# A change to a kernel

A Trainium2 kernel in raw Bass. Each change is traced through the code before it is run; then its result is given, and at the end why.

## The inputs

From the reference program:

~~~python
D_MODEL = 1024
BATCH = 1
SEQ = 512
DEPTH = 1
CHUNK = 64
HEAD_DIM = 64
A_HEADS = 4
IDX_HEADS = 4
IDX_DIM = 64
TOPK_MAX = 256
A_QBLOCK = 64
B_HEADS = 4
B_PREV_CHUNKS = 8
B_REL_PAST = 256
B_REL_FUTURE = CHUNK - 1
B_REL_SIZE = B_REL_PAST + B_REL_FUTURE + 1
C_HEADS = 4
C_KV_HEADS = 2
WINDOW = 128
C_PREV_CHUNKS = WINDOW // CHUNK - 1
D_HEADS = 4
SB_QBLOCK = 128
T5_BUCKETS = 32
T5_MAX_DIST = 128
T5_HEADS = A_HEADS + C_HEADS
N_BRANCH = 4
BRANCH_WIDTH = 4 * HEAD_DIM
D_FF = -(-(8 * D_MODEL) // (3 * 256)) * 256
ALPHA = (2 * DEPTH) ** 0.25
BETA = (8 * DEPTH) ** -0.25
LN_EPS = 1e-5
NEG_INF = -1e30
IN_WIDTH = sum(IN_SIZES)
kernel_name = 'hybrid_chunk_streaming_block'
_drawn_inputs = setup_inputs
def setup_inputs(seed: int = 0) -> dict:
    key = jax.random.key(seed)
    ks = jax.random.split(key, 14)
    def nrm(k, shape, scale):
        return jax.random.normal(k, shape, jnp.float32) * scale
    return {
        'x': nrm(ks[0], (BATCH, SEQ, D_MODEL), 1.0),
        'w_in': nrm(ks[1], (DEPTH, D_MODEL, IN_WIDTH), D_MODEL ** -0.5),
        'rel_bias_b': nrm(ks[2], (DEPTH, B_REL_SIZE, B_HEADS), 0.5),
        'sinks_c': nrm(ks[3], (DEPTH, C_HEADS), 1.0),
        'w_branch': nrm(ks[4], (DEPTH, N_BRANCH, BRANCH_WIDTH, D_MODEL), BETA * BRANCH_WIDTH ** -0.5),
        'w_out': nrm(ks[5], (DEPTH, D_MODEL, D_MODEL), BETA * D_MODEL ** -0.5),
        'ln_mix_g': 1.0 + nrm(ks[6], (DEPTH, D_MODEL), 0.02),
        'ln_mix_b': nrm(ks[7], (DEPTH, D_MODEL), 0.02),
        'w_ffn_in': nrm(ks[8], (DEPTH, D_MODEL, 2 * D_FF), D_MODEL ** -0.5),
        'w_ffn_out': nrm(ks[9], (DEPTH, D_FF, D_MODEL), BETA * D_FF ** -0.5),
        'ln_ffn_g': 1.0 + nrm(ks[10], (DEPTH, D_MODEL), 0.02),
        'ln_ffn_b': nrm(ks[11], (DEPTH, D_MODEL), 0.02),
        't5_table': nrm(ks[12], (T5_BUCKETS, T5_HEADS), 0.5),
    }
def setup_inputs(seed=0):
    import zlib
    import numpy as np
    out = dict(_drawn_inputs(seed))
    spreads = {}
    factors = {'rel_bias_b': 5.977,
     'sinks_c': 22.656,
     'ln_mix_b': 2.751,
     'ln_ffn_g': 8.556,
     'ln_ffn_b': 8.278,
     't5_table': 3.354}
    for name, (base, spread) in spreads.items():
        noise = np.random.default_rng([zlib.crc32(name.encode()), seed]).standard_normal(out[name].shape)
        drawn = base * np.exp(spread * noise) if base else spread * noise
        out[name] = jnp.asarray(drawn.astype(out[name].dtype))
    for name, factor in factors.items():
        out[name] = (out[name] * factor).astype(out[name].dtype)
    return out
~~~

## The kernel

This version passes the check below. Parts that the changes do not touch are left out, as marked.

~~~python
from contextlib import ExitStack
import concourse.bass as bass
from concourse import mybir
SEQ, D_MODEL = 512, 1024
P = 128
HEAD = 64
HEADS = 4
D_FF = 2816
ALPHA = 2.0 ** 0.25
LN_EPS = 1e-5
TOPK = 128
NEG = -1e30
# ... lines 13 to 18 left out
KT = D_MODEL // P
TOK = SEQ // P
CHUNK_COLS = 2048
CW = CHUNK_COLS // KT
FT = D_FF // P
PAIRS = D_FF // CW
# ... lines 25 to 37 left out
PIECES = [(k, k + 1) for k in range(KT - 2)] + [(KT - 2, KT)]
VALUE_PIECES = [(0, 1), (1, 2), (2, 4), (4, KT)]
VALUES_AT = {k: i for i, (k, _) in enumerate(VALUE_PIECES)}
OUT0 = N_SLOTS
# ... lines 42 to 47 stand in the diff
         + [("A", h, s) for h, s in enumerate((24, 25, 26, 29))])
UNIT_AT = {s: n for n, (kind, _, s) in enumerate(UNITS) if kind != "I"}
ROUNDS = {5: 7, 6: 2, 7: 6, 8: 1, 9: 6, 10: 1, 11: 6, 13: 1, 14: 1, 15: 2, 16: 2, 17: 1, 18: 2, 19: 3, 20: 3, 21: 3,
          22: 1}
assert sum(ROUNDS.values()) == 3 * (TOPK // 8)
MASK_SLOT = 22
HALF = [slice(0, SEQ // 2), slice(SEQ // 2, SEQ)]
# ... lines 55 to 82 left out
    return sum(banks_of(k) for k, _, _ in UNITS[:n])
def stage2_banks_before(n):
    return sum(banks_of(k) for k, _, _ in UNITS[:n] if k != "I")
# ... lines 86 to 106 left out
    return next(i for i, (_, w) in enumerate(SLOTS) if w == what)
def layer_program(nc, stream, xT, x, t5T, relR, sinks, g1c, b1c, g1, b1, g2, b2, out):
    f32, f32r, bf16 = mybir.dt.float32, mybir.dt.float32r, mybir.dt.bfloat16
    ACT, ALU, AX = mybir.ActivationFunctionType, mybir.AluOpType, mybir.AxisListType
    K = 1024
    base = -(-nc.sbuf_base // 32) * 32
    def at(name, offset, shape, dt):
        return nc.alloc_sbuf_tensor_at(name, shape, dt, offset=base + int(offset))
    x_hi = at("x_hi", 0, [P, KT, SEQ], f32r)
    x_lo = at("x_lo", 16 * K, [P, KT, SEQ], f32r)
    raw = at("raw", 32 * K, [P, 2, CHUNK_COLS], f32)
    w_all = at("w_all", 48 * K, [P, 6, CHUNK_COLS], f32r)
    w_hi, w_lo = w_all[:, 0:2], w_all[:, 2:4]
    R = 80 * K
# ... lines 121 to 123 left out
    def parts_of(c):
        return (early_hi, early_lo) if home(c) is None else (w_hi[:, home(c)], w_lo[:, home(c)])
# ... lines 126 to 138 left out
    pT_hi = at("pT_hi", R + 78 * K, [P, 1280], f32r)
    pT_lo, v_odd, o_sum = {}, {}, {}
    for kinds, first, summed in (("D", R + 88 * K, R + 95 * K), ("B", R + 28 * K, R + 46 * K), ("CA", R + 61 * K, R + 46 * K)):
        for kind in kinds:
            pT_lo[kind] = at(f"pT_lo_{kind}", first, [P, 1280], f32r)
            v_odd[kind] = at(f"v_stack_{kind}1", first + 5 * K, [P, TOK, P], f32r)
            o_sum[kind] = at(f"o_sum_{kind}", summed, [P, SEQ], f32)
    sel = at("sel", R + 83 * K, [P, 1280], f32)
    y_hi = at("y_hi", R + 38 * K, [P, KT, SEQ], f32r)
# ... lines 148 to 153 stand in the diff
    o_hi = at("o_hi", R + 104 * K, [P, 2, 2, SEQ], f32r)
    o_lo = at("o_lo", R + 112 * K, [P, 2, 2, SEQ], f32r)
    vec_t5 = at("vec_t5", R + 104 * K, [2 * HEADS, 640], f32)
    vec_rel = at("vec_rel", R + 107 * K, [HEADS, 640], f32)
    t5_sb = at("t5_sb", R + 110 * K, [2 * HEADS, 32], f32)
    rel_sb = at("rel_sb", R + 111 * K, [HEADS, REL_PAST + REL_FUTURE + 1], f32)
# ... lines 160 to 165 stand in the diff
    ident = at("ident", M, [P, P], f32)
    ident_bf = at("ident_bf", M + 512, [P, P], bf16)
    not_causal = at("not_causal", M + 768, [P, P], bf16)
# ... lines 169 to 172 left out
    for kinds, even_first, odd in (("ID", R + 36 * K, R + 98 * K), ("B", R + 36 * K, R + 22 * K),
                                   ("CA", R + 8 * K, R + 10 * K)):
        for kind in kinds:
# ... lines 176 to 205 left out
    log_var = tiny("log_var", 13, [P, TOK])
    part_mean = tiny("part_mean", 14, [P, 1])
    offset = tiny("offset", 15, [P, 2])
# ... lines 209 to 214 stand in the diff
        banks = [ctx.enter_context(nc.psum_tensor(f"bank{i}", [P, 512], f32)) for i in range(8)]
        prod, score, obank = banks[0:4], banks[4:7], banks[7]
        def sem(name):
            return ctx.enter_context(nc.semaphore(name))
        raw_loaded = [sem("raw_loaded_even"), sem("raw_loaded_odd")]
# ... lines 220 to 234 left out
        hi_ready, lo_ready = sem("hi_ready"), sem("lo_ready")
        out_chunk_done, ffn_chunk_done, merged = sem("out_chunk_done"), sem("ffn_chunk_done"), sem("merged")
# ... lines 237 to 251 left out
        x1_hi_ready, x1_lo_ready, x1_scaled = sem("x1_hi_ready"), sem("x1_lo_ready"), sem("x1_scaled")
        gate_done, up_done = sem("gate_done"), sem("up_done")
        tanh_ready, gated, hidden_ready, h_hi_ready, h_lo_ready = (
            sem("tanh_ready"), sem("gated"), sem("hidden_ready"), sem("h_hi_ready"), sem("h_lo_ready"))
        ffn_done, out_ready, norm_half_ready = sem("ffn_done"), sem("out_ready"), sem("norm_half_ready")
        gain_ready, fin_half_ready = sem("gain_ready"), sem("fin_half_ready")
        end_hi_ready, end_lo_ready = sem("end_hi_ready"), sem("end_lo_ready")
# ... lines 259 to 264 stand in the diff
            if kind == "C":
                return t[:, h % 2], t[:, 2], HEAD * (h // 2)
            if kind == "I":
                return t[:, h // 2], t[:, 2], HEAD * (h % 2)
            return t[:, h // 2], t[:, 2 + h // 2], HEAD * (h % 2)
        def stack_rows(kind, h):
            row = head_rows(kind, h)[2]
            return slice(row, row + HEAD), slice(HEAD - row, 2 * HEAD - row)
# ... lines 273 to 278 left out
            return v_odd[UNITS[n][0]] if n % 2 else v_even
        def bias_keys(kind, h, width):
            return bias[kind][:, h, 0:width][:, ::-1]
# ... lines 282 to 291 stand in the diff
            if c < OUT0:
                eng.wait_ge(tile_done, TILE0[c + 1])
            elif c < FIN0 - 1:
                eng.wait_ge(out_chunk_done, c - OUT0 + 1)
            elif c == FIN0 - 1:
                eng.wait_ge(mix_done, 2 * TOK)
            elif c < FOUT0:
                eng.wait_ge((gate_done, up_done)[(c - FIN0) % 2], 2 * ((c - FIN0) // 2 + 1))
            else:
                eng.wait_ge(ffn_chunk_done, c - FOUT0 + 1)
        def load_values(eng, i):
            k, end = VALUE_PIECES[i]
            eng.dma_start(by_tile(raw, 0)[:, k:end, 0:CVW],
                          stream[0].rearrange("p (k n) -> p k n", k=KT)[:, k:end, 0:CVW]).then_inc(values_loaded[i], 16)
        def values_of(w, i):
            k, end = VALUE_PIECES[i]
            return by_tile(w, 0)[:, k:end, 0:P]
        def third_piece(w, i):
            k, end = VALUE_PIECES[i]
            return w[:, CW * k:CW * end]
        @block.sync
        def _(sp):
            def load_third(i):
                done = third_loaded[i] if i < len(third_loaded) else raw_loaded[0]
                sp.dma_start(third_piece(early_raw, i), third_piece(stream[2], i)).then_inc(done, 16)
            sp.dma_start(xraw[:, 0:1, :], xT[:, 0:1, :]).then_inc(x_loaded[0], 16)
            for i, (k, end) in enumerate(PIECES):
                s = slice(CW * k, CW * end)
                if i and k in VALUES_AT:
                    load_values(sp, VALUES_AT[k])
                sp.dma_start(raw[:, 1, s], stream[1, :, s]).then_inc(first_loaded[i], 16)
                if i:
                    sp.dma_start(xraw[:, k:end, :], xT[:, k:end, :]).then_inc(x_loaded[i], 16)
                if k in VALUES_AT:
# ... lines 326 to 335 stand in the diff
            sp.wait_ge(out_ready, TOK)
            sp.dma_start(out[P * (TOK - 1):, 0:512], result[:, TOK - 1, 0:512]).then_inc(stored, 16)
            sp.wait_ge(out_ready, TOK + 2)
            sp.dma_start(out[P * (TOK - 1):, 768:], result[:, TOK - 1, 768:]).then_inc(stored, 16)
            sp.wait_ge(stored, 16 * (TOK + 2))
        @block.gpsimd
        def _(pool):
            steps = [0]
            def step(ins):
                steps[0] += 1
                ins.then_inc(pool_step, 1)
            def step_wait():
                pool.wait_ge(pool_step, steps[0])
# ... lines 349 to 353 left out
            step_wait()
# ... lines 355 to 367 left out
            lo = -(SEQ - 1)
            for a, b, bucket in t5_ranges(lo, P):
                first, end = VL - (b - lo), VL - (a - lo)
# ... lines 371 to 378 left out
            step_wait()
# ... lines 380 to 382 left out
            for tile, row, width in ((bias["B"], 2 * HEADS, 512), (bias["C"], HEADS, 256), (bias["A"], 0, 512)):
                first = vec_dram.offset + row * VL + 1
                pool.dma_start(tile[:], bass.AP(vec_dram.tensor, first, [[1, P], [VL, HEADS], [1, width]])).then_inc(bias_loaded, 16)
# ... lines 386 to 392 left out
            pool.dma_start(resid[:], x.rearrange("(t p) n -> p t n", p=P)).then_inc(resid_loaded, 16)
            wait_used(pool, N_SLOTS - 1)
            pool.dma_start(ln_g[:], bass.AP(g1.tensor, g1.offset, [[0, P], [1, D_MODEL]])).then_inc(ln1_loaded, 16)
            pool.dma_start(ln_b[:], bass.AP(b1.tensor, b1.offset, [[0, P], [1, D_MODEL]])).then_inc(ln1_loaded, 16)
            pool.wait_ge(ln1_loaded, 32)
            def root(tok):
                pool.wait_ge(squares_ready, tok + 1)
                pool.tensor_scalar(var_eps[:, tok:tok + 1], squares[:, tok:tok + 1], 1.0 / D_MODEL, LN_EPS, ALU.mult,
                                   ALU.add).then_inc(var_ready, 1)
                pool.wait_ge(var_ready, tok + 1)
# ... lines 403 to 413 stand in the diff
            def step(ins):
                steps[0] += 1
                ins.then_inc(act_step, 1)
            def step_wait():
                act.wait_ge(act_step, steps[0])
            def high(c):
                s = c % 2
                act.wait_ge(raw_loaded[s], 16 * (c // 2))
                wait_used(act, {PAIR + 1: 2, PAIR + 2: PAIR - 1}.get(c, c - 2))
                act.activation(parts_of(c)[0], raw[:, s, :], ACT.Copy).then_inc(hi_ready, 1)
            def empty_tile(c, j):
# ... lines 425 to 428 left out
                if kind == "G":
                    branch, quarter = what
                    if what == SLOTS[-1][1]:
                        act.activation(probs[:, 512 * j:512 * (j + 1)], src[:], ACT.Tanh, scale=0.5).then_inc(act_emptied, 1)
# ... lines 433 to 553 left out
            for i, (k, end) in enumerate(PIECES):
# ... lines 555 to 564 left out
                copy = act.activation(w_hi[:, 1, s], raw[:, 1, s], ACT.Copy)
# ... lines 566 to 632 left out
            def norm(tok, width=D_MODEL):
                act.wait_ge(rstd_ready, tok + 1)
                v = resid[:, tok, 0:width]
                act.activation(v, v, ACT.Identity, scale=rstd[:, tok:tok + 1], bias=shift[:, tok:tok + 1]).then_inc(norm_ready, 1)
# ... lines 637 to 642 left out
            def x1_high(half, first, end):
                for k in range(first, end):
                    act.wait_ge(x1t_ready, KT * half + k + 1)
                    act.activation(x_hi[:, k, HALF[half]], x1t[:, k, HALF[half]], ACT.Copy).then_inc(x1_hi_ready, 1)
# ... lines 647 to 652 left out
            high(FIN0)
# ... lines 654 to 656 left out
            high(FIN0 + 1)
            norm(3, D_MODEL // 2)
            def high_of(c, s, loads, used, count):
# ... lines 660 to 666 stand in the diff
                    high_of(FIN0 + 1 + 2 * p, (FIN0 + 1) % 2, p + (FIN0 + 1) // 2, up_done, 2 * p)
                for j in range(2):
                    act.wait_ge(gate_done, 2 * p + (j + 1))
# ... lines 670 to 689 stand in the diff
                step_wait()
                act.activation(rstd[:, one], log_var[:, one], ACT.Exp, scale=-0.5).then_inc(root_ready, 1)
            act.wait_ge(consts_ready, 1)
# ... lines 693 to 714 left out
        def _(dve):
            steps = [0]
            def step(ins):
                steps[0] += 1
                ins.then_inc(dve_step, 1)
            def step_wait():
                dve.wait_ge(dve_step, steps[0])
            def low(c, s=None):
                hi, lo = parts_of(c) if s is None else (w_hi[:, 1 - s], w_lo[:, 1 - s])
                s = c % 2 if s is None else s
                dve.wait_ge(hi_ready, c)
                dve.tensor_tensor(lo, raw[:, s, :], hi.bitcast(f32), ALU.subtract).then_inc(lo_ready, 1)
# ... lines 727 to 760 left out
            def index_unit(n):
                h = UNITS[n][1]
                dve.wait_ge(cvw_ready, 1)
                for b, r in enumerate((3, 2, 1)):
# ... lines 765 to 770 left out
                    else:
                        dve.wait_ge(index_used, 3 * (h - 1) + b + 1)
                        ins = dve.scalar_tensor_tensor(sel[:, s], probs[:, s], weight, sel[:, s], ALU.mult, ALU.add)
                    ins.then_inc(index_used, 1)
                if h == HEADS - 1:
                    dve.wait_ge(index_used, 3 * HEADS)
                    for b, r in enumerate((3, 2, 1)):
                        end = b * 512 + P * (r + 1)
# ... lines 779 to 881 left out
            for i, (k, end) in enumerate(PIECES):
# ... lines 883 to 901 left out
                part = dve.tensor_tensor(w_lo[:, 1, s], raw[:, 1, s], w_hi[:, 1, s].bitcast(f32), ALU.subtract)
# ... lines 903 to 911 left out
            for t in range(1, N_SLOTS):
# ... lines 913 to 980 left out
                if t == MASK_SLOT:
                    for b, r in enumerate((3, 2, 1)):
                        s = slice(b * 512, b * 512 + P * (r + 1))
                        last = dve.tensor_scalar(sel[:, s], sel[:, s], TAKEN / 2, NEG * UNSCALE, ALU.is_gt, ALU.mult)
                    step(last)
                    step_wait()
            for k in range(EARLY):
                y_low(k)
            for k in range(EARLY, KT):
                late_gate(k)
# ... lines 991 to 1001 stand in the diff
                                  ALU.add, ALU.mult).then_inc(mean_ready, 1)
            def refine(n, tok):
                one = slice(tok, tok + 1)
                if n:
                    if tok == TOK - 1:
                        dve.wait_ge(rest_var_ready, 2)
                        step(dve.tensor_tensor(var_eps[:, one], rest_var[:], offset[:, 0:1], ALU.subtract))
# ... lines 1009 to 1011 left out
                    step_wait()
                dve.wait_ge(root_ready, TOK * n + tok + 1)
                step(dve.scalar_tensor_tensor(newton[:, one], rstd[:, one], var_eps[:, one], rstd[:, one], ALU.mult, ALU.mult))
                step_wait()
                if n:
                    dve.scalar_tensor_tensor(rstd[:, one], newton[:, one], -3.0, rstd[:, one], ALU.add,
                                             ALU.mult).then_inc(rstd_ready, 1)
                    return
                step(dve.tensor_scalar(newton[:, one], newton[:, one], -0.5, 1.5, ALU.mult, ALU.add))
                step_wait()
                step(dve.tensor_tensor(rstd[:, one], rstd[:, one], newton[:, one], ALU.mult))
                step_wait()
                dve.tensor_tensor(shift[:, one], neg_mean[:, one], rstd[:, one], ALU.mult).then_inc(rstd_ready, 1)
            dve.wait_ge(resid_loaded, 16)
            def x1_turned(half):
                for k in range(KT):
                    dve.wait_ge(turned, 4 * half + k // 2 + 1)
                    first = SEQ // 2 * (k % 2)
                    dve.tensor_scalar(x1t[:, k, HALF[half]], banks[4 * half + k // 2][:, first:first + SEQ // 2], g1_col[:, k:k + 1],
                                      b1_col[:, k:k + 1], ALU.mult, ALU.add).then_inc(x1t_ready, 1)
            def x1_low(half, first, end):
                for k in range(first, end):
                    dve.wait_ge(x1_hi_ready, KT * half + k + 1)
                    dve.tensor_tensor(x_lo[:, k, HALF[half]], x1t[:, k, HALF[half]], x_hi[:, k, HALF[half]].bitcast(f32),
                                      ALU.subtract).then_inc(x1_lo_ready, 1)
# ... lines 1037 to 1046 left out
            dve.wait_ge(hi_ready, FIN0)
            for half in range(2):
                if half:
                    row_means(mix_done, 3)
                s = slice(CHUNK_COLS // 2 * half, CHUNK_COLS // 2 * (half + 1))
                dve.tensor_tensor(w_lo[:, 1 - fin, s], raw[:, fin, s], w_hi[:, 1 - fin, s].bitcast(f32),
                                  ALU.subtract).then_inc(lo_ready if half else fin_half_ready, 1)
            x1_low(0, KT // 2, KT)
            refine(0, TOK - 1)
# ... lines 1056 to 1062 stand in the diff
                    x1_low(1, 0, KT)
                for j in range(2):
# ... lines 1065 to 1070 stand in the diff
                        scale_rows(tok)
                for j in range(2):
                    dve.wait_ge(up_done, 2 * p + (j + 1))
# ... lines 1074 to 1079 stand in the diff
                                      h_hi[:, bass.ds(2 * p + j, 1), :].bitcast(f32), ALU.subtract).then_inc(h_lo_ready, 1)
            def scale_rows(tok):
                if tok == 0:
                    dve.wait_ge(turned, KT)
                    dve.wait_ge(ln1_loaded, 32)
                step(dve.tensor_tensor(resid[:, tok, :], resid[:, tok, :], ln_g[:], ALU.mult))
# ... lines 1086 to 1098 stand in the diff
                                              ALU.add, ALU.mult))
            def finish(tok, s=slice(0, D_MODEL)):
                dve.wait_ge(rstd_ready, TOK + tok + 1)
                step_wait()
                dve.scalar_tensor_tensor(result[:, tok, s], result[:, tok, s], rstd[:, tok:tok + 1], ln_b[:, s],
                                         ALU.mult, ALU.add).then_inc(out_ready, 1)
# ... lines 1105 to 1117 stand in the diff
            last = slice(TOK - 1, TOK)
            step(end_sum(0))
            step_wait()
            dve.tensor_scalar(part_mean[:], sums[:, 0, last], -2.0 / D_MODEL, None, ALU.mult).then_inc(part_mean_ready, 1)
# ... lines 1122 to 1124 left out
            dve.tensor_scalar(neg_mean[:, last], sums[:, 0, last], sums[:, 1, last], -1.0 / D_MODEL,
                              ALU.add, ALU.mult).then_inc(mean_ready, 1)
            dve.wait_ge(mean_ready, 2 * TOK)
            dve.wait_ge(part_squares_ready, 1)
            dve.tensor_scalar(offset[:, 1:2], part_squares[:, 0:1], 1.0 / D_MODEL, LN_EPS, ALU.mult, ALU.add).then_inc(part_var_ready, 1)
# ... lines 1130 to 1134 left out
        def _(pe):
            PARTS = ((0, 0), (0, 1), (1, 0))
# ... lines 1137 to 1156 left out
            def first_chunks():
                tiles = ([columns(0, 0, P, CW)] + [columns(1, P * j, P, CW) for j in range(2)]
                         + [columns(None, P * j, P, CW) for j in range(2)])
                homes = [*prod, score[2]]
# ... lines 1161 to 1249 left out
            def unit_scores(n):
# ... lines 1251 to 1263 left out
                for tiles in order:
                    for r in tiles:
                        b, col, k0, width = score_place(kind, r)
# ... lines 1267 to 1277 left out
            def unit_stage2(n):
# ... lines 1279 to 1284 left out
                for bank_keys in order:
                    for kb in bank_keys:
                        b, col, q0, width = key_place(kind, kb)
                        for r in range(q0 // P, (q0 + width) // P):
                            pb, pcol, k0, _ = score_place(kind, r)
                            p0 = pb * 512 + pcol + P * kb - k0
                            c0 = col + P * r - q0
# ... lines 1292 to 1336 left out
            def turn(half):
# ... lines 1338 to 1348 left out
            def last_chunks_by_tokens(tile, c0, n_chunks, chunk_signal, done, left_ready):
                pe.wait_ge(lo_ready, c0 + n_chunks - 2)
                pe.wait_ge(left_ready, 2 * n_chunks)
                for tok in range(TOK):
# ... lines 1353 to 1356 left out
                    if tok == TOK - 1:
                        ins.then_inc(chunk_signal, 1)
                    order = [(half, kk) for half in range(2) for kk in range(2)]
                    if tok == 0:
                        order = [(half, kk) for kk in range(2) for half in range(2)]
                    for half, kk in order:
                        if tok == 0 and half == 0:
                            pe.wait_ge(end_lo_ready, kk + 1)
                        for n in range(len(PARTS)):
# ... lines 1366 to 1383 stand in the diff
                                    ins = tile(j, tok, kk, n, half)
                    ins.then_inc(chunk_signal, 1)
                if before_last is None:
                    last_chunks_by_tokens(tile, c0, n_chunks, chunk_signal, done, left_ready)
                    return
                for j, tok in [(0, 0), (0, 1), (1, 0), (1, 1), (0, 2), (1, 2), (0, 3), (1, 3)]:
                    j += n_chunks - 2
                    if tok == 0:
                        pe.wait_ge(lo_ready, c0 + j)
                        pe.wait_ge(left_ready, 2 * j + 2)
                    if j == n_chunks - 2 and tok == TOK - 1:
                        before_last()
                    for half in range(2):
                        for kk in range(2):
                            for n in range(len(PARTS)):
                                ins = tile(j, tok, kk, n, half)
                        if j == n_chunks - 1:
                            ins.then_inc(done, 1)
                    if j == n_chunks - 2 and tok == TOK - 1:
                        ins.then_inc(chunk_signal, 1)
            pe.wait_ge(dve_emptied, EMPTIED_BY.count("dve"))
            pe.wait_ge(probsT_ready, stage2_banks_before(len(UNITS)))
            pe.wait_ge(o_lo_ready, HEADS * len(BRANCH_ORDER))
            rows_product(OUT0, KT // 2, (y_hi, y_lo), out_chunk_done, mix_done, y_lo_ready,
                         lambda: pe.wait_ge(act_emptied, EMPTIED_BY.count("act")), lambda: turn(0))
            def x1_tiles(which, half, tiles=(0, 1)):
                w = [columns(home(FIN0 + which), P * j, P, CW) for j in range(2)]
                early, late = range(KT // 2), range(KT // 2, KT)
                steps = ([(0, 0, k) for k in range(KT)] + [(0, 1, k) for k in early] + [(1, 0, k) for k in range(KT)]
                         + [(0, 1, k) for k in late])
                for n, (a, b, k) in enumerate(steps):
                    pe.wait_ge(x1_lo_ready if b else x1_hi_ready, KT * half + k + 1)
                    if n == 0:
                        pe.wait_ge(hi_ready, FIN0 + which)
                    if n == KT + KT // 2:
                        if which == 0 and half == 0:
                            pe.wait_ge(fin_half_ready, 1)
                        else:
                            pe.wait_ge(lo_ready, FIN0 + which)
                    if n == 2 * KT and which == 0 and half == 0:
                        pe.wait_ge(lo_ready, FIN0)
                    for j in tiles:
                        if n == 0 and half == 0:
                            pe.wait_ge(x1t_ready, 2 * (2 * which + j + 1))
                        ins = pe.matmul(banks[2 * which + j][:, HALF[half]], w[j][a](k), (x_hi, x_lo)[b][:, k, HALF[half]],
# ... lines 1429 to 1435 stand in the diff
                    x1_tiles(1, 0, (0,))
                    x1_tiles(0, 1)
                    x1_tiles(1, 1, (0,))
                    products(banks[3][:], columns(home(FIN0 + 1), P, P, CW), x_all, range(KT)).then_inc(up_done, 1)
                    return
                for which, signal, freed in ((0, gate_done, gated), (1, up_done, hidden_ready)):
                    pe.wait_ge(lo_ready, 2 * p + (FIN0 + which))
                    for j in range(2):
                        if not early:
                            pe.wait_ge(freed, 2 * p + (j - 3))
# ... lines 1446 to 1454 stand in the diff
def kernel(**inputs):
    import numpy as np
    import concourse.bacc as bacc
# ... lines 1458 to 1461 left out
    every = slice(None)
# ... lines 1463 to 1466 left out
    stream = np.zeros((N_CHUNKS, P, CHUNK_COLS), np.float32)
    for c, (kind, what) in enumerate(SLOTS):
# ... lines 1469 to 1507 left out
~~~

## The check

Each version is built for the chip and then run in the instruction-level simulator with its race detector on. The run must end, and the outputs must be finite and agree with the reference within bounds. A version can fail by a data race, a semaphore race, a deadlock, NaN or inf, wrong values, a read of memory that it has not written, or a refusal by the build. The simulator fills memory that was never written with NaN and refuses most reads of bytes that still belong to an earlier tile.

## Change 1, to the kernel above

~~~diff
--- before.py
+++ after.py
@@ -42,6 +42,14 @@
 FIN0 = OUT0 + 4
 FOUT0 = FIN0 + 2 * PAIRS
 N_CHUNKS = FOUT0 + FT // 2
+BLOCKED = 8
+N_LOADS = N_CHUNKS + BLOCKED
+PLAIN0 = FOUT0 + 2 * BLOCKED
+FIRST_PASS = ((2, 1, (4, 5)), (1, 0, (6, 7)), (0, 3, (0, 1)), (3, 2, (2, 3)))
+SECOND_PASS = ((0, 0, (4, 5)), (2, 2, (6, 7)), (1, 1, (0, 1)))
+ADDS = ((0, 0, 0, 1, True), (1, 0, 0, 1, False), (1, 1, 1, 1, True), (2, 0, 0, 1, False), (2, 1, 0, 1, True),
+        (3, 0, 0, -1, False), (3, 0, 1, 1, True),
+        (4, 1, 0, 1, False), (4, 1, 1, -1, False), (5, 0, 1, 1, False), (5, 1, 1, 1, False), (6, 1, 1, 1, False))
 INDEX_SLOT = 3
 UNITS = ([("I", h, INDEX_SLOT + h // 2) for h in range(4)] + [("D", h, 6 + 2 * h) for h in range(4)]
          + [("B", h, 13 + h) for h in range(4)] + [("C", h, 18 + i) for i, h in enumerate((0, 2, 1, 3))]
@@ -148,6 +156,15 @@
     y_lo = at("y_lo", R + 54 * K, [P, KT, SEQ], f32r)
     h_hi = at("h_hi", R, [P, FT, SEQ], f32r)
     h_lo = at("h_lo", R + 44 * K, [P, FT, SEQ], f32r)
+    h_hi4 = at("h_hi4", R, [P, 2 * FT, 256], f32r)
+    h_lo4 = at("h_lo4", R + 44 * K, [P, 2 * FT, 256], f32r)
+    mixed = at("mixed", R + 80 * K, [P, 5, 256], f32)
+    g_hi = at("g_hi", R + 85 * K, [P, 3, 256], f32r)
+    g_lo = at("g_lo", R + 116 * K, [P, 3, 256], f32r)
+    g_back = at("g_back", 0, [P, 5, 2, 3, 256], f32r)
+    spare = at("spare", R + 112 * K, [P, CHUNK_COLS], f32)
+    kept = [at(f"kept{i}", R + 4 * K * j + 44 * K * lo, [P, 2, 512], f32)
+            for i, (j, lo) in enumerate(((3, 0), (3, 1), (4, 0), (4, 1), (5, 0), (5, 1), (6, 0)))]
     xraw = at("xraw", R + 88 * K, [P, KT, SEQ], f32)
     gates = at("gates", R + 88 * K, [P, KT, SEQ], f32)
     resid = at("resid", R + 88 * K, [P, TOK, D_MODEL], f32)
@@ -160,6 +177,7 @@
     ln_g = at("ln_g", R + 104 * K, [P, D_MODEL], f32)
     ln_b = at("ln_b", R + 108 * K, [P, D_MODEL], f32)
     swi = at("swi", R + 112 * K, [P, 2, SEQ], f32)
+    swi4 = at("swi4", R + 112 * K, [P, 4, 256], f32)
     result = at("result", 32 * K, [P, TOK, D_MODEL], f32)
     x1t = at("x1t", R + 72 * K, [P, KT, SEQ], f32)
     M = R + 120 * K
@@ -209,6 +227,7 @@
     part_squares = tiny("part_squares", 16, [P, 2])
     rest_var = tiny("rest_var", 17, [P, 1])
     VL = SEQ + P
+    g_dram = nc.dram_tensor("second_pass_lefts", (2 * BLOCKED, P, 3, 256), f32r, kind="Internal").ap()
     vec_dram = nc.dram_tensor("bias_vectors", (3 * HEADS, VL), f32, kind="Internal").ap()
     ctx = ExitStack()
     with ctx:
@@ -259,6 +278,10 @@
         part_mean_ready, end_sum_ready = sem("part_mean_ready"), sem("end_sum_ready")
         part_squares_ready, rest_var_ready = sem("part_squares_ready"), sem("rest_var_ready")
         part_var_ready = sem("part_var_ready")
+        spare_loaded, sums_ready = sem("spare_loaded"), sem("sums_ready")
+        mixed_ready, g_hi_ready, g_lo_ready, g_stored = sem("mixed_ready"), sem("g_hi_ready"), sem("g_lo_ready"), sem("g_stored")
+        g_loaded = [sem(f"g_loaded{j}") for j in range(BLOCKED)]
+        part_done, part_taken = sem("part_done"), sem("part_taken")
         block = ctx.enter_context(nc.Block())
         def head_rows(kind, h):
             t = qk[kind]
@@ -282,10 +305,24 @@
         def ffn_pairs(eng, pair):
             pair(0, 0, first=True, early=True)
             pair(1, 1, early=True)
-            with eng.Fori(2, PAIRS - 1, 2) as p:
+            with eng.Fori(2, BLOCKED, 2) as p:
                 pair(p, 0)
                 pair(p + 1, 1)
-            pair(PAIRS - 1, 0)
+            for p in range(BLOCKED, PAIRS):
+                pair(p, p % 2, plain=True)
+        def raw_of(q):
+            if q < 2:
+                return raw[:, 1 - q], raw_loaded[1 - q], 16 * ((FOUT0 + q) // 2)
+            i, turn = (1, 0, 2)[(q - 2) % 3], (q - 2) // 3
+            if i == 2:
+                return spare, spare_loaded, 16 * (turn + 1)
+            return raw[:, i], raw_loaded[i], 16 * ((FOUT0 + 1 - i) // 2 + turn + 1)
+        def width_of(q):
+            return 1536 if BLOCKED <= q < 2 * BLOCKED else CHUNK_COLS
+        def g_parts(j):
+            if j < 5:
+                return g_back[:, j, 0], g_back[:, j, 1]
+            return h_hi4[:, 4 * (j - 5):4 * (j - 5) + 3, :], h_lo4[:, 4 * (j - 5):4 * (j - 5) + 3, :]
         def by_tile(w, s):
             return w[:, s, :].rearrange("p (k n) -> p k n", k=KT)
         def wait_used(eng, c):
@@ -326,10 +363,17 @@
                     load_third(VALUES_AT[k])
             sp.wait_ge(lo_ready, 1)
             sp.dma_start(raw[:, 1, :], stream[3]).then_inc(raw_loaded[1], 16)
-            with sp.Fori(4, N_CHUNKS - 1, 2) as c:
+            with sp.Fori(4, FOUT0 + 1, 2) as c:
                 for j in range(2):
                     sp.wait_ge(lo_ready, c - 2 + j)
                     sp.dma_start(raw[:, j, :], stream[bass.ds(c + j, 1)].rearrange("a p n -> p (a n)")).then_inc(raw_loaded[j], 16)
+            for q in range(1, N_LOADS - FOUT0):
+                place, loaded, _ = raw_of(q)
+                if q == 4:
+                    sp.wait_ge(h_lo_ready, FT)
+                else:
+                    sp.wait_ge(lo_ready, FOUT0 + q - (2 if q < 4 else 3))
+                sp.dma_start(place[:], stream[FOUT0 + q - (BLOCKED if q >= BLOCKED else 0)]).then_inc(loaded, 16)
             for tok in range(TOK - 1):
                 sp.wait_ge(out_ready, tok + 1)
                 sp.dma_start(out[tok * P:(tok + 1) * P, :], result[:, tok, :]).then_inc(stored, 16)
@@ -403,11 +447,25 @@
                 pool.tensor_tensor(rstd[:, tok:tok + 1], var_eps[:, tok:tok + 1], minus_half[:], ALU.pow).then_inc(root_ready, 1)
             for tok in range(TOK):
                 root(tok)
+            def store_lefts(p):
+                pool.wait_ge(g_lo_ready, p + 1)
+                for i, part in enumerate((g_hi, g_lo)):
+                    pool.dma_start(g_dram[2 * p + i], part[:]).then_inc(g_stored, 16)
+            store_lefts(0)
             pool.wait_ge(x1_scaled, TOK)
             pool.dma_start(ln_g[:], bass.AP(g2.tensor, g2.offset, [[0, P], [1, D_MODEL]])).then_inc(ln2_loaded, 16)
             pool.dma_start(ln_b[:], bass.AP(b2.tensor, b2.offset, [[0, P], [1, D_MODEL]])).then_inc(ln2_loaded, 16)
             pool.wait_ge(ln2_loaded, 32)
             pool.tensor_scalar(ln_g[:], ln_g[:], -0.5, 1.0, ALU.mult, ALU.mult).then_inc(gain_ready, 1)
+            for p in range(1, BLOCKED):
+                store_lefts(p)
+            pool.wait_ge(g_stored, 32 * BLOCKED)
+            pool.wait_ge(up_done, FT)
+            for j in range(BLOCKED):
+                if j >= 5:
+                    pool.wait_ge(ffn_chunk_done, j - 4)
+                for i, part in enumerate(g_parts(j)):
+                    pool.dma_start(part, g_dram[2 * j + i]).then_inc(g_loaded[j], 16)
         @block.scalar
         def _(act):
             steps = [0]
@@ -660,7 +718,7 @@
                 act.wait_ge(raw_loaded[s], loads * 16)
                 act.wait_ge(used, count)
                 act.activation(w_hi[:, 1 - s, :], raw[:, s, :], ACT.Copy).then_inc(hi_ready, 1)
-            def ffn_pair(p, parity, first=False, early=False):
+            def ffn_pair(p, parity, first=False, early=False, plain=False):
                 if first:
                     x1_high(1, 0, KT)
                 else:
@@ -670,20 +728,52 @@
                     if not first:
                         act.wait_ge(h_lo_ready, 2 * p + (j - 1))
                     act.activation(swi[:, j, :], banks[4 * parity + j][:], ACT.Tanh, scale=0.5).then_inc(tanh_ready, 1)
+                if plain and p == PAIRS - 1:
+                    act.wait_ge(sums_ready, 1)
                 high_of(FIN0 + 2 + 2 * p, FIN0 % 2, p + (FIN0 + 2) // 2, gate_done, 2 * p + 2)
+                if not plain:
+                    act.wait_ge(hidden_ready, 2 * p + 2)
+                    act.wait_ge(mixed_ready, p + 1)
+                    act.activation(h_hi4[:, bass.ds(4 * p, 3), :], mixed[:, 0:3, :], ACT.Copy)
+                    act.activation(h_hi4[:, bass.ds(4 * p + 3, 1), :], swi4[:, 3:4, :], ACT.Copy).then_inc(h_hi_ready, 2)
+                    if not first:
+                        act.wait_ge(g_stored, 32 * p)
+                    act.activation(g_hi[:, 0:2, :], mixed[:, 3:5, :], ACT.Copy)
+                    act.activation(g_hi[:, 2:3, :], swi4[:, 0:1, :], ACT.Copy).then_inc(g_hi_ready, 1)
+                    return
                 for j in range(2):
                     act.wait_ge(hidden_ready, 2 * p + (j + 1))
                     act.activation(h_hi[:, bass.ds(2 * p + j, 1), :], swi[:, j:j + 1, :], ACT.Copy).then_inc(h_hi_ready, 1)
             ffn_pairs(act, ffn_pair)
             act.preload_act_table_set("natural_log_exp_and_others")
-            for c in range(FOUT0, N_CHUNKS - 2):
-                high(c + 1)
-            end = (N_CHUNKS - 1) % 2
-            act.wait_ge(raw_loaded[end], 16 * ((N_CHUNKS - 1) // 2))
-            wait_used(act, N_CHUNKS - 3)
+            def take(first, homes):
+                for i, pair in enumerate(homes):
+                    if i < len(homes) - 1:
+                        act.wait_ge(part_done, first + i + 1 - (first > 0))
+                    else:
+                        act.wait_ge(ffn_chunk_done, BLOCKED * (1 + (first > 0)))
+                    for a in range(2):
+                        copy = act.activation(kept[first + i][:, a, :], banks[pair[a]][:], ACT.Copy)
+                    copy.then_inc(part_taken, 1)
+            for q in range(1, N_LOADS - FOUT0 - 1):
+                place, loaded, count = raw_of(q)
+                if q < 2 * BLOCKED:
+                    act.wait_ge(sums_ready, q + 1)
+                else:
+                    act.wait_ge(loaded, count)
+                wait_used(act, FOUT0 + q - 2)
+                s = slice(0, width_of(q))
+                act.activation(parts_of(FOUT0 + q)[0][:, s], place[:, s], ACT.Copy).then_inc(hi_ready, 1)
+                if q == BLOCKED:
+                    take(0, [pair for _, _, pair in FIRST_PASS])
+                if q == 2 * BLOCKED:
+                    take(len(FIRST_PASS), [pair for _, _, pair in SECOND_PASS])
+            place, loaded, count = raw_of(N_LOADS - 1 - FOUT0)
+            act.wait_ge(loaded, count)
+            wait_used(act, N_LOADS - 3)
             for kk in range(2):
                 s = slice(D_MODEL * kk, D_MODEL * (kk + 1))
-                act.activation(w_hi[:, 1 - end, s], raw[:, end, s], ACT.Copy).then_inc(end_hi_ready, 1)
+                act.activation(parts_of(N_LOADS - 1)[0][:, s], place[:, s], ACT.Copy).then_inc(end_hi_ready, 1)
             def root(tok, value, scale, bias):
                 one = slice(tok, tok + 1)
                 step(act.activation(log_var[:, one], value, ACT.Ln, scale=scale, bias=bias))
@@ -991,11 +1081,11 @@
                 y_low(k)
             for c in range(OUT0, FIN0 - 1):
                 low(c + 1)
-            def row_means(done, tok):
+            def row_means(done, tok, scale=ALPHA):
                 for half in range(2):
                     dve.wait_ge(done, 2 * tok + half + 1)
                     v = resid[:, tok, 512 * half:512 * (half + 1)]
-                    step(dve.scalar_tensor_tensor(v, v, ALPHA, banks[2 * tok + half][:], ALU.mult, ALU.add,
+                    step(dve.scalar_tensor_tensor(v, v, scale, banks[2 * tok + half][:], ALU.mult, ALU.add,
                                                   accum_out=sums[:, half, tok:tok + 1]))
                 step_wait()
                 dve.tensor_scalar(neg_mean[:, tok:tok + 1], sums[:, 0, tok:tok + 1], sums[:, 1, tok:tok + 1], -1.0 / D_MODEL,
@@ -1056,7 +1146,21 @@
             dve.wait_ge(rstd_ready, TOK)
             v = resid[:, TOK - 1, D_MODEL // 2:]
             dve.tensor_scalar(v, v, rstd[:, TOK - 1:TOK], shift[:, TOK - 1:TOK], ALU.mult, ALU.add).then_inc(norm_half_ready, 1)
-            def ffn_pair(p, parity, first=False, early=False):
+            def block_sums(q):
+                place, loaded, count = raw_of(q)
+                w11, w12, w21, w22 = [place[:, 512 * i:512 * (i + 1)] for i in range(4)]
+                dve.wait_ge(loaded, count)
+                if q < BLOCKED:
+                    step(dve.tensor_tensor(w12, w11, w22, ALU.add))
+                    step_wait()
+                    step(dve.tensor_tensor(w11, w21, w11, ALU.subtract))
+                    step_wait()
+                    dve.tensor_tensor(w21, w21, w22, ALU.add).then_inc(sums_ready, 1)
+                else:
+                    step(dve.tensor_tensor(w21, w12, w22, ALU.subtract))
+                    step_wait()
+                    dve.tensor_tensor(w12, w11, w12, ALU.add).then_inc(sums_ready, 1)
+            def ffn_pair(p, parity, first=False, early=False, plain=False):
                 low(2 * p + (FIN0 + 1), (FIN0 + 1) % 2)
                 if first:
                     x1_turned(1)
@@ -1065,6 +1169,8 @@
                     dve.wait_ge(tanh_ready, 2 * p + (j + 1))
                     dve.scalar_tensor_tensor(swi[:, j, :], swi[:, j, :], 1.0, banks[4 * parity + j][:], ALU.add,
                                              ALU.mult).then_inc(gated, 1)
+                if plain and p == PAIRS - 1:
+                    block_sums(0)
                 low(2 * p + (FIN0 + 2), FIN0 % 2)
                 if early:
                     for tok in (2 * p, 2 * p + 1):
@@ -1074,6 +1180,25 @@
                     dve.wait_ge(gated, 2 * p + (j + 1))
                     dve.scalar_tensor_tensor(swi[:, j, :], swi[:, j, :], 0.5, banks[4 * parity + 2 + j][:], ALU.mult,
                                              ALU.mult).then_inc(hidden_ready, 1)
+                if not plain:
+                    dve.wait_ge(hidden_ready, 2 * p + 2)
+                    e1, e2, o1, o2 = [swi4[:, i:i + 1, :] for i in range(4)]
+                    dve.tensor_tensor(mixed[:, 0:1, :], e1, o2, ALU.add)
+                    dve.tensor_tensor(mixed[:, 1:2, :], o1, o2, ALU.subtract)
+                    dve.tensor_tensor(mixed[:, 2:4, :], swi4[:, 0:2, :], swi4[:, 2:4, :], ALU.add)
+                    dve.tensor_tensor(mixed[:, 4:5, :], e2, e1, ALU.subtract).then_inc(mixed_ready, 1)
+                    dve.wait_ge(mixed_ready, p + 1)
+                    dve.wait_ge(g_hi_ready, p + 1)
+                    dve.tensor_tensor(g_lo[:, 0:2, :], mixed[:, 3:5, :], g_hi[:, 0:2, :].bitcast(f32), ALU.subtract)
+                    dve.tensor_tensor(g_lo[:, 2:3, :], e1, g_hi[:, 2:3, :].bitcast(f32), ALU.subtract).then_inc(g_lo_ready, 1)
+                    dve.wait_ge(h_hi_ready, 2 * p + 2)
+                    dve.tensor_tensor(h_lo4[:, bass.ds(4 * p, 3), :], mixed[:, 0:3, :],
+                                      h_hi4[:, bass.ds(4 * p, 3), :].bitcast(f32), ALU.subtract)
+                    dve.tensor_tensor(h_lo4[:, bass.ds(4 * p + 3, 1), :], o2,
+                                      h_hi4[:, bass.ds(4 * p + 3, 1), :].bitcast(f32), ALU.subtract).then_inc(h_lo_ready, 2)
+                    return
+                if p == BLOCKED:
+                    dve.wait_ge(g_stored, 32 * BLOCKED)
                 for j in range(2):
                     dve.wait_ge(h_hi_ready, 2 * p + (j + 1))
                     dve.tensor_tensor(h_lo[:, bass.ds(2 * p + j, 1), :], swi[:, j:j + 1, :],
@@ -1086,13 +1211,35 @@
                 step_wait()
                 dve.tensor_tensor(resid[:, tok, :], resid[:, tok, :], ln_b[:], ALU.add).then_inc(x1_scaled, 1)
             ffn_pairs(dve, ffn_pair)
-            for c in range(FOUT0, N_CHUNKS - 2):
-                low(c + 1)
-            end = (N_CHUNKS - 1) % 2
+            def add_part(n):
+                part, i, j, sign, first = ADDS[n]
+                v = resid[:, 2 * i:2 * i + 2, 512 * j:512 * (j + 1)]
+                dve.wait_ge(part_taken, part + 1)
+                step_wait()
+                if first:
+                    step(dve.scalar_tensor_tensor(v, v, ALPHA, kept[part][:], ALU.mult, ALU.add))
+                else:
+                    step(dve.tensor_tensor(v, v, kept[part][:], ALU.add if sign > 0 else ALU.subtract))
+            block_sums(1)
+            dve.wait_ge(x1_scaled, TOK)
+            for q in range(1, N_LOADS - FOUT0 - 1):
+                if q + 1 < 2 * BLOCKED:
+                    block_sums(q + 1)
+                hi, lo = parts_of(FOUT0 + q)
+                s = slice(0, width_of(q))
+                dve.wait_ge(hi_ready, FOUT0 + q)
+                dve.tensor_tensor(lo[:, s], raw_of(q)[0][:, s], hi[:, s].bitcast(f32), ALU.subtract).then_inc(lo_ready, 1)
+                if BLOCKED < q < 2 * BLOCKED:
+                    add_part(q - BLOCKED - 1)
+            for n in range(BLOCKED - 1, len(ADDS)):
+                add_part(n)
+            place = raw_of(N_LOADS - 1 - FOUT0)[0]
+            hi, lo = parts_of(N_LOADS - 1)
             for kk in range(2):
                 s = slice(D_MODEL * kk, D_MODEL * (kk + 1))
                 dve.wait_ge(end_hi_ready, kk + 1)
-                dve.tensor_tensor(w_lo[:, 1 - end, s], raw[:, end, s], w_hi[:, 1 - end, s].bitcast(f32), ALU.subtract).then_inc(end_lo_ready, 1)
+                dve.tensor_tensor(lo[:, s], place[:, s], hi[:, s].bitcast(f32), ALU.subtract).then_inc(end_lo_ready, 1)
+            step_wait()
             def center(tok, s=slice(0, D_MODEL)):
                 dve.wait_ge(mean_ready, TOK + tok + 1)
                 step(dve.scalar_tensor_tensor(result[:, tok, s], resid[:, tok, s], neg_mean[:, tok:tok + 1], ln_g[:, s],
@@ -1105,13 +1252,13 @@
             def end_sum(half):
                 dve.wait_ge(ffn_done, 2 * (TOK - 1) + half + 1)
                 v = resid[:, TOK - 1, 512 * half:512 * (half + 1)]
-                return dve.scalar_tensor_tensor(v, v, ALPHA, banks[2 * (TOK - 1) + half][:], ALU.mult, ALU.add,
+                return dve.scalar_tensor_tensor(v, v, 1.0, banks[2 * (TOK - 1) + half][:], ALU.mult, ALU.add,
                                                 accum_out=sums[:, half, TOK - 1:TOK])
             dve.wait_ge(x1_scaled, TOK)
             dve.wait_ge(gain_ready, 1)
             dve.wait_ge(end_lo_ready, 2)
             for tok in range(TOK - 1):
-                row_means(ffn_done, tok)
+                row_means(ffn_done, tok, 1.0)
                 center(tok)
                 refine(1, tok)
                 finish(tok)
@@ -1366,18 +1513,20 @@
                             ins = tile(n_chunks - 1, tok, kk, n, half)
                         if kk:
                             ins.then_inc(done, 1)
-            def rows_product(c0, n_chunks, left, chunk_signal, done, left_ready, first_banks_free, before_last=None):
+            def rows_product(c0, n_chunks, left, chunk_signal, done, left_ready, first_banks_free, before_last=None, k0=0):
                 def tile(j, tok, kk, n, half):
                     (a, b), k, first = PARTS[n], 2 * j + kk, D_MODEL * kk + 512 * half
-                    return pe.matmul(banks[2 * tok + half][:], left[a][:, k, P * tok:P * (tok + 1)],
+                    return pe.matmul(banks[2 * tok + half][:], left[a][:, k0 + k, P * tok:P * (tok + 1)],
                                      parts_of(c0 + j)[b][:, first:first + 512], start=k == 0 and n == 0,
                                      stop=k == 2 * n_chunks - 1 and n == len(PARTS) - 1)
                 for j in range(n_chunks - 2):
                     pe.wait_ge(lo_ready, c0 + j)
                     for kk in range(2):
                         pe.wait_ge(left_ready, 2 * j + kk + 1)
-                        for tok in (2, 3, 0, 1):
-                            if j == 0 and kk == 0 and tok == 0:
+                        for tok in (1, 2, 3, 0) if k0 else (2, 3, 0, 1):
+                            if k0 and j == 0 and kk == 0 and tok != 1:
+                                pe.wait_ge(part_taken, len(FIRST_PASS) + {2: 1, 3: 2, 0: 3}[tok])
+                            if not k0 and j == 0 and kk == 0 and tok == 0:
                                 first_banks_free()
                             for n in range(len(PARTS)):
                                 for half in range(2):
@@ -1429,7 +1578,7 @@
                                         start=n == 0, stop=n == len(steps) - 1)
                         if half and n == len(steps) - 1:
                             ins.then_inc((gate_done, up_done)[which], 1)
-            def ffn_pair(p, parity, first=False, early=False):
+            def ffn_pair(p, parity, first=False, early=False, plain=False):
                 if first:
                     x1_tiles(0, 0)
                     turn(1)
@@ -1446,9 +1595,34 @@
                         products(banks[4 * parity + 2 * which + j][:], columns(home(FIN0 + which), P * j, P, CW), x_all,
                                  range(KT)).then_inc(signal, 1)
             ffn_pairs(pe, ffn_pair)
+            def blocked_pass(second):
+                for j in range(BLOCKED):
+                    c = FOUT0 + BLOCKED * second + j
+                    pe.wait_ge(lo_ready, c)
+                    if second:
+                        pe.wait_ge(g_loaded[j], 32)
+                        lefts, first_left = g_parts(j), 0
+                    else:
+                        lefts, first_left = (h_hi4, h_lo4), 4 * j
+                    for i, (block, left, homes) in enumerate(SECOND_PASS if second else FIRST_PASS):
+                        if j == 0 and second:
+                            pe.wait_ge(part_taken, i + 1)
+                        if j == 0 and not second and i == 2:
+                            pe.wait_ge(hidden_ready, FT)
+                        for tok in range(2):
+                            for n, (a, b) in enumerate(PARTS):
+                                ins = pe.matmul(banks[homes[tok]][:], lefts[a][:, first_left + left, P * tok:P * (tok + 1)],
+                                                parts_of(c)[b][:, 512 * block:512 * (block + 1)], start=j == 0 and n == 0,
+                                                stop=j == BLOCKED - 1 and n == len(PARTS) - 1)
+                        if j == BLOCKED - 1 and i < len(SECOND_PASS if second else FIRST_PASS) - 1:
+                            ins.then_inc(part_done, 1)
+                    ins.then_inc(ffn_chunk_done, 1)
             pe.wait_ge(hidden_ready, FT - 2)
-            rows_product(FOUT0, FT // 2, (h_hi, h_lo), ffn_chunk_done, ffn_done, h_lo_ready,
-                         lambda: pe.wait_ge(hidden_ready, FT))
+            pe.wait_ge(h_lo_ready, 2 * BLOCKED)
+            blocked_pass(False)
+            blocked_pass(True)
+            pe.wait_ge(h_lo_ready, FT)
+            rows_product(PLAIN0, FT // 2 - BLOCKED, (h_hi, h_lo), ffn_chunk_done, ffn_done, h_lo_ready, None, k0=2 * BLOCKED)
 def _chunk(w, rows, cols):
     part = w[rows, cols]
     return part.reshape(part.shape[0] // P, P, part.shape[1]).transpose(1, 0, 2)
~~~

### Trace

1. Hunks in order.
   - Constants and tables: `BLOCKED`, `N_LOADS`, `PLAIN0`, pass tables, `ADDS`.
   - Buffers: `h_hi4`, `h_lo4`, `mixed`, `g_hi`, `g_lo`, `g_back`, `spare`, `kept`, `swi4`, and DRAM `g_dram`.
   - Sixteen new semaphores.
   - `ffn_pairs` is cut to a loop over pairs 2 to 7, with plain pairs 8 to 10 after it.
   - Sync: loads rotate over three places.
   - Pool: stores and reloads lefts.
   - Scalar: mixed highs, `take`.
   - Vector: `block_sums`, mixed sums, `add_part`, final scale 1.0.
   - Tensor: `blocked_pass` twice, then `rows_product` with `k0=16`.

2. Numbers. FT = 22 and PAIRS = 11. The old loop `Fori(4, N_CHUNKS - 1, 2)` loads pairs of chunks up to N_CHUNKS-1, so N_CHUNKS is even and FOUT0 is odd. The definition of N_SLOTS is left out; take FOUT0 = 57 as a sample with that parity. Then N_CHUNKS = 68, N_LOADS = 76, PLAIN0 = 73, leaving 3 plain chunks = FT//2 - 8.

3. Do the load places and counts agree? The new loop `Fori(4, FOUT0 + 1, 2)` ends with chunks 56 and 57. Chunk 57 lands in raw[1] with count 28, and `raw_of(0)` gives raw[1], 16*28. q=1 gives raw[0], 16*29, matching chunk 58. q=2 gives raw[1] 29, q=3 raw[0] 30, q=4 spare 1, q=5 raw[1] 30. The last, q=18, has (16)%3 = 1, so raw[0]. All agree.

4. May a load overwrite unread bytes? q=1 waits `lo_ready` 56, the last reader of raw[0]. q=2 waits 57, q=3 waits 58. q=4 waits `h_lo_ready` 22, after all `swi` readers; `g_lo`, also under `spare`, is covered because vector waited `g_stored` 256 at pair 8. q=5 waits 59, the low part of q=2. The low part follows the high copy through `hi_ready`, so both readers are finished.

5. `block_sums`, q<8: w12 = w11+w22, wait, w11 = w21-w11, wait, w21 = w21+w22. Each overwrite is separated by `step_wait`. The original w12 is lost, but q=8..15 reload `stream[FOUT0 + q - 8]`. For those, w21 = w12-w22, then w12 = w11+w12. Scalar waits `sums_ready` q+1; for q=0 it waits 1 in pair 10, after vector's `block_sums(0)`, which precedes `low(57)`. No cycle there.

6. Algebra. `swi4` is e1, e2, o1, o2, that is A11, A21, A12, A22. `mixed` is A11+A22, A12-A22, A11+A12, A21+A22, A21-A11. First pass: (A12-A22)(w21+w22), (A11+A22)(w11+w22), A22(w21-w11), (A11+A12)w22. Second: (A21+A22)w11, A11(w12-w22), (A21-A11)(w11+w12). These are the seven Strassen products.
   - C11 takes parts 0+1+2-3.
   - C12 takes 3+5.
   - C21 takes 2+4.
   - C22 takes 1-4+5+6.
   `ADDS` lists exactly these twelve. The first touch of each block carries ALPHA, once each. Hence `row_means(ffn_done, tok, 1.0)` and `end_sum` with 1.0 are right.

7. Buffer overlaps, offsets from R. `mixed` 80–85K and `g_hi` 85–88K lie over x1t (72–88K) and h_lo tiles 18 to 21. Is x1t still read? Vector runs `x1_low(1, 0, KT)` in pair 0 first, and that waits every scalar high. Pair 7 writes h_lo4 at 72–76K, below `mixed`. Pair 8 waits `g_stored` 256 before its lows. `g_lo` 116–119K is clear of `swi` 112–116K. `g_back` takes 30K over x_hi/x_lo; Pool waits `up_done` 22, the last matmul reading x.

8. Pair loop, p=0, 1, 7. Vector writes `mixed`, then increments `mixed_ready` to p+1. Scalar waits it, writes `h_hi4`, increments by 2, waits `g_stored` 32p, writes `g_hi`. Vector's `g_lo` waits `g_hi_ready` p+1, which implies the old `g_lo` was stored. The two DMAs share `g_stored`, but 32p is the whole total outstanding, so no partial mixture satisfies it. Next `tanh` waits `h_lo_ready` at 2p+1 of the finished pair; the +2 lands after the last `swi4` read. Pool's `store_lefts(0)` precedes its `x1_scaled` wait; rows 2 and 3 are scaled in pair 1 before vector needs store 1. No cycle.

9. Increment of 2 from a compute instruction: would the build refuse? The Trainium skill's front page says compute semaphores increment by 1, without naming any refusal. This stays a small residual risk.

10. Pool reloads. f32r destinations count as casts in the Trainium skill's DMA page, and casts need GpSimd, which issues them. `g_stored` 256 orders the DRAM write before the read. For j=5,6,7 the targets are h_hi4 tiles 0–2, 4–6, 8–10, guarded by `ffn_chunk_done` 1, 2, 3, the chunks that read them. `g_loaded[j]` 32 needs both DMAs.

11. `kept` lies at 12K, 16K, 20K, 24K and at 56K, 60K, 64K. These are the lefts of pairs 3 to 6, whose last first-pass read precedes j=7's part 0 signal. Plain tiles begin at 32K and 76K; reloads end at 11K and 55K. Disjoint.

12. Banks. First pass uses 4–7 after `hidden_ready` 20, and 0–3 after 22. `part_done` counts 1,2,3 then 4,5; `take` waits 1,2,3 and `ffn_chunk_done` 8, later 4,5 and 16. Second-pass reuse waits `part_taken` 1,2,3. In the plain part, tok 2, 3, 0 wait 5, 6, 7. Tok 1 on banks 2,3 has no wait: is part 3 out? PE needs `lo_ready` 73 (q=16). Vector issues that after `add_part(5)` at q=14, which waited `part_taken` 4. That closes it.

13. Deadlock around `take`. At q=8 scalar has released high 8 and waits for chunk 8 of the first pass, which needs only low q=7. Vector reached that before `low(9)`. At q=16 high 73 is out; PE's second pass needs lows to q=15, already possible. q=17 waits used 16; the end waits `ffn_chunk_done` 17, from plain j=0. The last helper waits `lo_ready` 74 = q 17, produced. Its middle lines are left out.

14. Final part: `add_part` 7..11 waits up to `part_taken` 7, then `step_wait`. Result overwrites raw after `end_lo_ready` 2. Matmuls are 512 wide, one bank each, start flag once per bank per pass. New semaphores are sixteen; the total is not formable.

15. No fault found. The riskiest access is the plain product on banks 2 and 3, closed by `add_part(5)`'s wait `part_taken` 4 ahead of `lo_ready` 73. Remaining risk is the +2 increments and unseen lines. The forecast is a pass.

Verdict before the run: it passes the check (chance of passing: 80 in 100).

### Result

The version read memory that it had not written, or went out of bounds.

~~~text
RuntimeError: Attempt to read data for sbuf tensor swi4_112 (id: 69) accessed memory that's potentially conflicting with
  - swi_111 (line 122, 
~~~

## Trying a fix

The cut-off message refuses a read through `swi4`, whose bytes belong to `swi`. Line 122 of the changed file is the allocating `return` in `at`; it locates no access. `swi` and `swi4` are separate tensors at `R + 112 * K`. In pair 0, `tanh` and both vector products write `swi`; after `hidden_ready` 2, vector's `mixed` sums read those bytes through `swi4`, which nothing writes. The added `swi4` allocation and its readers set this off; no wait can cure it. A repair can read the quarters through `swi`: quarter i is row i // 2, columns from 256 * (i % 2). All printed `swi4` readers then need this, scalar's two included. `h_hi4`, `h_lo4`, `g_back`, `spare` and `kept` are written under the names that read them.

~~~diff
--- before.py
+++ after.py
@@ -178,5 +178,4 @@
     ln_b = at("ln_b", R + 108 * K, [P, D_MODEL], f32)
     swi = at("swi", R + 112 * K, [P, 2, SEQ], f32)
-    swi4 = at("swi4", R + 112 * K, [P, 4, 256], f32)
     result = at("result", 32 * K, [P, TOK, D_MODEL], f32)
     x1t = at("x1t", R + 72 * K, [P, KT, SEQ], f32)
@@ -736,9 +735,9 @@
                     act.wait_ge(mixed_ready, p + 1)
                     act.activation(h_hi4[:, bass.ds(4 * p, 3), :], mixed[:, 0:3, :], ACT.Copy)
-                    act.activation(h_hi4[:, bass.ds(4 * p + 3, 1), :], swi4[:, 3:4, :], ACT.Copy).then_inc(h_hi_ready, 2)
+                    act.activation(h_hi4[:, bass.ds(4 * p + 3, 1), :], swi[:, 1:2, 256:512], ACT.Copy).then_inc(h_hi_ready, 2)
                     if not first:
                         act.wait_ge(g_stored, 32 * p)
                     act.activation(g_hi[:, 0:2, :], mixed[:, 3:5, :], ACT.Copy)
-                    act.activation(g_hi[:, 2:3, :], swi4[:, 0:1, :], ACT.Copy).then_inc(g_hi_ready, 1)
+                    act.activation(g_hi[:, 2:3, :], swi[:, 0:1, 0:256], ACT.Copy).then_inc(g_hi_ready, 1)
                     return
                 for j in range(2):
@@ -1183,8 +1182,9 @@
                 if not plain:
                     dve.wait_ge(hidden_ready, 2 * p + 2)
-                    e1, e2, o1, o2 = [swi4[:, i:i + 1, :] for i in range(4)]
+                    e1, e2, o1, o2 = [swi[:, j:j + 1, 256 * a:256 * (a + 1)] for j in range(2) for a in range(2)]
+                    evens, odds = [swi[:, j, :].rearrange("p (a n) -> p a n", a=2) for j in range(2)]
                     dve.tensor_tensor(mixed[:, 0:1, :], e1, o2, ALU.add)
                     dve.tensor_tensor(mixed[:, 1:2, :], o1, o2, ALU.subtract)
-                    dve.tensor_tensor(mixed[:, 2:4, :], swi4[:, 0:2, :], swi4[:, 2:4, :], ALU.add)
+                    dve.tensor_tensor(mixed[:, 2:4, :], evens, odds, ALU.add)
                     dve.tensor_tensor(mixed[:, 4:5, :], e2, e1, ALU.subtract).then_inc(mixed_ready, 1)
                     dve.wait_ge(mixed_ready, p + 1)
~~~

Every quarter is now read through the tensor that wrote it, at the same addresses, so this refusal should go. The views have the old shapes, and the split follows the form in `by_tile`; no count or space total grows. The failed run stopped early, so the loads, both blocked passes and `kept` are still untried. Their printed counts and offsets close, but `home`, the last helper and numeric bounds rest partly on unseen lines. Chance of passing: 77 in 100.

The patched version passed the check.

The run confirms that reading the quarters through `swi` ends the refusal, and that the loads, both blocked passes and the outputs pass the check; the patched version was not run on a chip. The patch reads the same bytes in the same order, so it only quiets the check. It gives up no overlap and no part of the change. The five edits ran together, so none is proven alone.

## Why change 1 failed

The deciding rule is in the stated check, which refuses most reads of bytes that still belong to an earlier tile. The message and the passing patch agree with bytes belonging to the tensor through which they were last written, whatever other name is placed at their address. Before the change, the printed lines wrote and read the gated values as `swi` alone.

On a chip both names give the same address, and `dve.wait_ge(hidden_ready, 2 * p + 2)` orders the read, so only the checker objects. The repair satisfies its ownership rule without changing a byte accessed.

The trace in hindsight. Step 6 went wrong: it wrote "`swi4` is e1, e2, o1, o2" and went straight to the algebra, assuming that equal offset and size make the two names one buffer. Step 7 compared `mixed`, `g_hi`, `g_lo` and `g_back` with their neighbours, and step 8 followed the waits, without asking under which name the bytes were written. A search of the diff for writes to `swi4` beside the stated refusal would have decided the case, against step 15. Step 9 left open whether the build would refuse the increment of 2; it does not, for the patched version keeps it and passes. Step 10 holds: the reloads into `h_hi4` are ordered, and they are written and read under one name.

To carry over. When a change adds a second tensor at an existing offset to regroup data already there, look for a write under the new name before its first read; in this simulator a shared address is not enough for most reads, while a slice or rearranged view of the written tensor passes.
